# A change to a kernel

A Trainium2 kernel in raw Bass for eight cores. Each change is traced through the code before it is run; then its result is given, and at the end why.

## The inputs

From the reference program:

~~~python
D_MODEL = 1024
BATCH = 8
SEQ = 2048
DEPTH = 1
DEC_BATCH = 128
DEC_SEQ = 8
PAST_LEN = 16384
PAGE_SIZE = 128
D_A = D_MODEL
D_B = D_MODEL
K_A = 3
K_B = 31
PLE_DIM = 256
EPS = 1e-6
LN_EPS = 1e-5
SPLITS = [D_A, 2 * D_A, 3 * D_A, 4 * D_A,
          4 * D_A + D_B, 4 * D_A + 2 * D_B, 4 * D_A + 3 * D_B,
          4 * D_A + 3 * D_B + D_MODEL]
D_IN = 4 * D_A + 3 * D_B + 2 * D_MODEL
kernel_name = "hybrid_shortconv_conformer_conv_decoder_step"
def setup_inputs(seed: int = 0) -> dict:
    key = jax.random.key(seed)
    ks = jax.random.split(key, 24)
    f32 = jnp.float32
    def nrm(k, shape, scale):
        return jax.random.normal(k, shape, f32) * scale
    return {
        "x_prompt": nrm(ks[0], (BATCH, SEQ, D_MODEL), 1.0),
        "x_sample": nrm(ks[1], (DEC_BATCH, DEC_SEQ, D_MODEL), 1.0),
        "state_conv_a": nrm(ks[2], (DEPTH, DEC_BATCH, K_A - 1, D_A), 1.0),
        "state_conv_b": nrm(ks[3], (DEPTH, DEC_BATCH, K_B - 1, D_B), 0.5),
        "p_prompt": nrm(ks[4], (DEPTH, BATCH, SEQ, PLE_DIM), 1.0),
        "p_sample": nrm(ks[5], (DEPTH, DEC_BATCH, DEC_SEQ, PLE_DIM), 1.0),
        "g_mix": 1.0 + nrm(ks[6], (DEPTH, D_MODEL), 0.02),
        "w_in": nrm(ks[7], (DEPTH, D_MODEL, D_IN), D_MODEL ** -0.5),
        "w_conv_a": nrm(ks[8], (DEPTH, K_A, D_A), K_A ** -0.5),
        "w_out_a": nrm(ks[9], (DEPTH, D_A, D_MODEL), D_A ** -0.5),
        "w_conv_b": nrm(ks[10], (DEPTH, K_B, D_B), K_B ** -0.5),
        "b_conv_b": nrm(ks[11], (DEPTH, D_B), 0.02),
        "ln_g": 1.0 + nrm(ks[12], (DEPTH, D_B), 0.02),
        "ln_b": nrm(ks[13], (DEPTH, D_B), 0.02),
        "w_out_b": nrm(ks[14], (DEPTH, D_B, D_MODEL), D_B ** -0.5),
        "w_o": nrm(ks[15], (DEPTH, D_MODEL, D_MODEL), D_MODEL ** -0.5),
        "w_pe": nrm(ks[16], (DEPTH, PLE_DIM, D_MODEL), PLE_DIM ** -0.5),
        "g_ple": 1.0 + nrm(ks[17], (DEPTH, D_MODEL), 0.02),
        "w_pg": nrm(ks[18], (DEPTH, D_MODEL, D_MODEL), D_MODEL ** -0.5),
        "g_final": 1.0 + nrm(ks[19], (D_MODEL,), 0.02),
    }
~~~

## The kernel

This version passes the check below. Parts that the changes do not touch are left out, as marked.

~~~python
import contextlib
import numpy as np
import concourse.bass as bass
import concourse.mybir as mybir
from concourse.bass_utils import run_bass_kernel_spmd
F32 = mybir.dt.float32
BF16 = mybir.dt.bfloat16
AF = mybir.ActivationFunctionType
ALU = mybir.AluOpType
D = 1024
NCH = 8
EPS = 1e-6
LN_EPS = 1e-5
NTOK = 2176
NP = 1024
NS = 128
TM = NP + NS
NPH = 16
NCOL = 64
V_GMIX, V_GPLE, V_B2, V_LNG, V_LNB, V_WCA, V_MK = 0, 8, 16, 24, 32, 40, 64
NV = 66
BLOCKS = [
# ... lines 23 to 25 left out
W = 2 + NCOL
def token_rows():
    rows = []
    for b in BLOCKS:
        for ph in range(NPH):
            rows += [b["t0"] + NPH * i + ph for i in range(NCOL)]
    rows += list(range(2048, NTOK))
    return np.array(rows)
class Sched:
    def __init__(self, nc):
        self.nc = nc
        self.ops = []
        self.last_writer = {}
        self.readers = {}
        self.chan_count = {}
        self.alias = {}
    def add(self, eng, fn, reads=(), writes=(), dma=None):
        idx = len(self.ops)
        chan = eng if dma is None else ("dma", dma)
        writes = list(writes)
        over = writes + [a for w in writes for a in self.alias.get(w, [])]
        deps = set()
        for r in reads:
            w = self.last_writer.get(r)
            if w is not None:
                deps.add(w)
        for r in over:
            w = self.last_writer.get(r)
            if w is not None:
                deps.add(w)
            for rd in self.readers.get(r, {}).values():
                deps.add(rd)
        keep = set()
        for d in deps:
            o = self.ops[d]
            if o["chan"] == eng and dma is None:
                if eng == "pe":
                    continue
            keep.add(d)
        for r in reads:
            self.readers.setdefault(r, {})[chan] = idx
        for r in writes:
            self.last_writer[r] = idx
            self.readers[r] = {}
        seq = None
        if dma is not None:
            seq = self.chan_count.get(chan, 0) + 1
            self.chan_count[chan] = seq
        self.ops.append(dict(eng=eng, chan=chan, fn=fn, deps=keep, dma=dma, seq=seq,
                             signal=dma is not None))
        for d in keep:
            self.ops[d]["signal"] = True
        return idx
    def emit(self, final_wait_eng="sp"):
# ... lines 80 to 82 left out
        for o in ops:
            if o["dma"] is None and o["signal"]:
                cnt[o["chan"]] = cnt.get(o["chan"], 0) + 1
                o["seq"] = cnt[o["chan"]]
        chans = []
        for o in ops:
            if o["signal"] and o["chan"] not in chans:
                chans.append(o["chan"])
        with contextlib.ExitStack() as st:
            sems = {}
            for c in chans:
                nm = "s_" + (c if isinstance(c, str) else "d_" + str(c[1]))
                sems[c] = st.enter_context(nc.semaphore(nm))
            block = st.enter_context(nc.Block())
            final = {}
            for o in ops:
                if o["dma"] is not None:
                    final[o["chan"]] = o["seq"] * 16
            def run(engname, e):
                waited = {}
                for o in ops:
# ... lines 104 to 106 left out
                    for d in o["deps"]:
                        od = ops[d]
                        v = od["seq"] * (16 if od["dma"] is not None else 1)
                        if v > need.get(od["chan"], 0):
                            need[od["chan"]] = v
# ... lines 112 to 117 left out
                    if o["signal"]:
                        ins.then_inc(sems[o["chan"]], 16 if o["dma"] is not None else 1)
                if engname == final_wait_eng:
                    for c, v in final.items():
# ... lines 122 to 124 left out
            def _(e):
                run("pe", e)
            @block.scalar
            def _(e):
                run("act", e)
            @block.vector
            def _(e):
                run("dve", e)
            @block.gpsimd
            def _(e):
                run("pool", e)
            @block.sync
            def _(e):
                run("sp", e)
def build_program():
    nc = bass.Bass("TRN2", target_bir_lowering=False)
    def din(name, shape):
        return nc.dram_tensor(name, shape, F32, kind="ExternalInput").ap()
    def dout(name, shape):
        return nc.dram_tensor(name, shape, F32, kind="ExternalOutput").ap()
# ... lines 145 to 164 left out
    vd = [nc.dram_tensor(f"vd{i}", [NCH, NPH, 128, W], BF16).ap() for i, b in enumerate(BLOCKS)]
    vdn = nc.dram_tensor("vdn", [NCH, 8, 128, 16], BF16).ap()
    st_d = [nc.dram_tensor(f"st{i}", [2, NP + b["ns"]], F32).ap() for i, b in enumerate(BLOCKS)]
    with contextlib.ExitStack() as st:
        def sb(name, shape, dt):
            return st.enter_context(nc.sbuf_tensor("t_" + name, shape, dt))
        S = Sched(nc)
        places = {}
        class Region:
            def __init__(self, name, nbytes):
                self.name = name
                self.f = sb(name, [128, nbytes // 4], F32)
                self.b = self.f.bitcast(BF16)
                places[name] = []
            def at(self, lo, n, dt, res=(), group=None):
                size = 4 if dt == F32 else 2
                for r in res:
                    places[self.name].append((r, lo, lo + n * size, group or r))
                v = self.f if dt == F32 else self.b
                return v[:, lo // size:lo // size + n]
        def finish_alias():
            for lst in places.values():
                for r, lo, hi, g in lst:
                    S.alias.setdefault(r, [])
                    S.alias[r] += [r2 for r2, lo2, hi2, g2 in lst if lo < hi2 and lo2 < hi and g != g2]
        idb = sb("idb", [128, 128], BF16)
        onesq = sb("onesq", [128, 32], F32)
        vecs = sb("vecs", [128, NV], F32)
        mhalf = sb("mhalf", [128, 1], F32)
        halo_v = sb("halo_v", [128, NCH, NPH, 2], BF16)
        hista = sb("hista", [128, NCH, 32], F32)
        halo_s = sb("halo_s", [128, NCH, 2], F32)
        ssq = sb("ssq", [128, 64], F32)
        msq = sb("msq", [128, 64], F32)
        rsd = sb("rsd", [128, 64], F32)
        vkeep = [sb(f"vkeep{i}", [128, 160], F32) for i in range(2)]
        skeep = sb("skeep", [128, NCH, 34], F32)
        uT = sb("uT", [128, NCH, TM], BF16)
        NRING = 14
        ring = [sb(f"ring{i}", [128, D], BF16) for i in range(NRING)]
        YA = Region("ya", NCH * TM * 2)
        yaT = YA.b.rearrange("p (k n) -> p k n", k=NCH)
        for k in range(NCH):
            YA.at(k * TM * 2, TM, BF16, [f"ya{k}"])
        gfin = YA.at(0, D, F32, ["gfin"])
        gmixb = YA.at(4096, D, F32, ["gmixb"])
        pT = YA.at(8192, 2 * TM, BF16, ["pT"]).rearrange("p (q n) -> p q n", q=2)
        CB = Region("c", NCH * TM * 4)
        cbuf = CB.f.rearrange("p (k n) -> p k n", k=NCH)
        cbufb = CB.b.rearrange("p (k n) -> p k n", k=NCH)
        for k in range(NCH):
            o = k * TM * 4
            CB.at(o, TM, F32, [f"c{k}", f"c{k}s"], group=f"c{k}")
            CB.at(o, TM, BF16, [f"yb{k}"])
            CB.at(o + 2 * TM, TM, BF16, [f"m{k}"])
            CB.at(o, D, F32, [f"x{k}"])
        RB = NCOL * W * 2
        WR = Region("wr", 36864)
        R = [WR.at(RB * i, RB // 2, BF16, [f"R{i}_{s}" for s in range(3)], group=f"R{i}") for i in range(2)]
        o = 2 * RB
        RS = [WR.at(o + 2048 * i, D, BF16, [f"RS{i}h", f"RS{i}n"], group=f"RS{i}") for i in range(2)]
        o += 4096
        wcv = [WR.at(o + 4096 * i, 2 * D, BF16, [f"wcv{i}_0", f"wcv{i}_1"], group=f"wcv{i}") for i in range(2)]
        o += 8192
        wcs = [WR.at(o + 2048 * i, D, BF16, [f"wcs{i}"]) for i in range(2)]
        wo_t = [WR.at(2048 * k, D, BF16, [f"wo{k}"]) for k in range(NCH)]
        wpg_t = [WR.at(16384 + 2048 * k, D, BF16, [f"wpg{k}"]) for k in range(NCH)]
        wpe_t = [WR.at(32768 + 2048 * k, D, BF16, [f"wpe{k}"]) for k in range(2)]
        TA = Region("ta", 2 * TM * 4)
        tas = [TA.at(TM * 4 * i, TM, F32, [f"ta{i}"]) for i in range(2)]
        u2T = [TA.at(2048 * i, D, BF16, [f"u2T{i}"]).rearrange("p (k t) -> p k t", k=NCH) for i in range(2)]
        junk = TA.at(4096, D, BF16, ["junk"])
        NTMP = 6
        TP = Region("tmp", NTMP * TM * 4)
        tmp = [TP.at(TM * 4 * i, TM, F32, [f"tmp{i}"]) for i in range(NTMP)]
        Abuf = [TP.at(TM * 4 * i, D, F32, [f"A{i}"]) for i in range(2)]
        Bbuf = [TP.at(TM * 4 * (2 + i), D, F32, [f"B{i}_0", f"B{i}_1"], group=f"B{i}") for i in range(2)]
        ybuf = [TP.at(TM * 4 * (4 + i), D, F32, [f"yt{i}_0", f"yt{i}_1"], group=f"yt{i}") for i in range(2)]
        SX = 128 + NP + 32 + NS
        VB = NPH * W * 2
        XV = Region("xv", max(2 * SX * 4 + 2 * VB + 512, 4 * 4096))
        sext = [XV.at(SX * 4 * i, SX, F32, [f"sext{i}{q}" for q in ("", "l", "h", "g", "n")], group=f"sext{i}")
                for i in range(2)]
        vt = [XV.at(2 * SX * 4 + VB * i, VB // 2, BF16, [f"vt{i}a", f"vt{i}b", f"vt{i}h"], group=f"vt{i}")
              for i in range(2)]
        vn = [XV.at(2 * SX * 4 + 2 * VB + 256 * i, 128, BF16, [f"vn{i}"]) for i in range(2)]
        NXS = 4
        xs = [XV.at(4096 * i, D, F32, [f"xs{i}"]) for i in range(NXS)]
        AC = Region("acc", 2 * TM * 4)
        accs = AC.at(0, TM, F32, ["accs"])
        accq = AC.at(TM * 4, TM, F32, ["accq"])
        xb = [AC.at(2048 * i, D, BF16, [f"xb{i}"]) for i in range(2)]
        xn = [AC.at(4096 + 2048 * i, D, BF16, [f"xn{i}"]) for i in range(2)]
        finish_alias()
        ps = st.enter_context(nc.psum_tensor("ps", [128, 8, 512], F32))
        psb = ps.bitcast(BF16)
        psf = ps.rearrange("p b n -> p (b n)")
        tfree_list = list(range(NTMP))
        def talloc():
            while not tfree_list:
                assert pend or act_pend
                drain(0.01)
                if not tfree_list:
                    act_flush()
            k = tfree_list.pop(0)
            return tmp[k], f"tmp{k}"
        def tfree(r):
            tfree_list.append(int(r[3:]))
        WL = []
        def wcol(c0, j):
            return w_in[c0 * NCH + j, :, :]
        def plan_weights():
            def glu(j):
                return [wcol(5, j), wcol(4, j)]
            def s3w(j):
                return [wcol(2, j), wcol(1, j), wcol(3, j), wcol(0, j)]
            def s5a(j):
                return [wcol(7, j), w_oa[j, :, :]]
            def s5b(j):
                return [wcol(8, j), w_ob[j, :, :]]
# ... lines 285 to 299 left out
        def pump(maxn=4, after=()):
            n = 0
            while n < maxn and wst["nl"] < len(WL) and wst["nl"] - NRING < wst["nd"]:
                n += 1
                t = wst["nl"]
                wst["nl"] += 1
                k = t % NRING
                src = WL[t]
                S.add("pool", lambda e, k=k, src=src: e.dma_start(out=ring[k][:, :], in_=src),
                      reads=after, writes=[f"ring{k}"], dma=f"ring{k}")
        def wuse():
            t = wst["nu"]
            wst["nu"] += 1
            if t >= wst["nl"]:
                pump(NRING)
            assert t < wst["nl"]
            return t % NRING
        def wdone(n=1):
            wst["nd"] += n
            pump()
        stat_ctr = [0]
        def stat_col():
            c = stat_ctr[0] % 64
            stat_ctr[0] += 1
            return c
        def sq_sum(src_ap, src_res, n=D):
            c = stat_col()
            S.add("act", lambda e, c=c: e.activation(out=junk[:, 0:n], in_=src_ap, func=AF.Square,
                                                     accum_out=ssq[:, c:c + 1]),
                  reads=src_res, writes=["junk", f"ssq{c}"])
            return c
        def rs_of(cols, half=False):
            f = 4.0 if half else 1.0
            add, ares = f * EPS, []
            for c in cols:
                S.add("pool", lambda e, c=c, add=add: e.tensor_scalar(
                    out=msq[:, c:c + 1], in0=ssq[:, c:c + 1], scalar1=f / D, scalar2=add,
                    op0=ALU.mult, op1=ALU.add),
                    reads=[f"ssq{c}"] + ares, writes=[f"msq{c}"])
                add, ares = msq[:, c:c + 1], [f"msq{c}"]
            S.add("pool", lambda e, c=c: e.tensor_tensor(out=rsd[:, c:c + 1], in0=msq[:, c:c + 1],
                                                         in1=mhalf[:, 0:1], op=ALU.pow),
                  reads=[f"msq{c}", "mhalf"], writes=[f"rsd{c}"])
            return rsd[:, c:c + 1], f"rsd{c}"
        def rms_stats(src_ap, src_res, half=False):
            return rs_of([sq_sum(src_ap, src_res)], half)
        def vcol(off, j=0):
            return vecs[:, off + j:off + j + 1]
        def tiles_of(b):
            blk = BLOCKS[b]
            return [blk["row0"] + 128 * i for i in range((NP + blk["ns"]) // 128)]
        def next_count(t, nt, nn_all, nn):
            if nn >= nn_all:
                return 0
            return 2 if t == 1 and nn_all - nn > nt - t else 1
        XU = []
        for b in range(len(BLOCKS)):
# ... lines 357 to 366 left out
        def xload(upto):
            while xst["nl"] < min(upto, len(XU)):
                u = xst["nl"]
                xst["nl"] += 1
                k = u % NXS
                S.add("sp", lambda e, k=k, r=XU[u]: e.dma_start(out=xs[k], in_=x_d[r:r + 128, :]),
                      writes=[f"xs{k}"], dma=f"xs{k}")
        def xuse(row0):
            u = xst["nu"]
            xst["nu"] += 1
            assert XU[u] == row0 and u < xst["nl"], (u, row0, xst["nl"])
            return u
        def xdone(u):
            xst["done"].add(u)
            while xst["nd"] in xst["done"]:
                xst["nd"] += 1
            xload(min(xst["nd"] + NXS, xst["cap"]))
        pend = []
        def bg(cost, fn):
            pend.append((cost, fn))
        def drain(budget=99.0):
            while pend and budget > 0:
                c, fn = pend.pop(0)
                budget -= c
                fn()
        act_pend = []
        def act_flush():
            while act_pend:
                act_pend.pop(0)()
        S.add("sp", lambda e: e.dma_start(out=cbuf[:, 0, 0:D], in_=x_d[0:128, :]), writes=["x0"], dma="x0")
        S.add("pool", lambda e: e.dma_start(out=idb[:], in_=ident_d), writes=["idb"], dma="idb")
        S.add("sp", lambda e: e.dma_start(out=vecs[:], in_=vecs_d), writes=["vecs"], dma="vecs")
        for i in range(1, 8):
# ... lines 400 to 405 left out
        S.add("dve", lambda e: e.tensor_scalar(out=vecs[:, V_B2:V_B2 + 8], in0=vecs[:, V_B2:V_B2 + 8], scalar1=2.0,
                                               scalar2=None, op0=ALU.mult), reads=["vecs"], writes=["vecs"])
        S.add("act", lambda e: e.activation(out=ssq[:, 63:64], in_=onesq[:, 0:1], func=AF.Square),
              reads=["onesq"], writes=["ssq63"])
        S.add("act", lambda e: e.activation(out=ssq[:, 63:64], in_=onesq[:, 0:1], func=AF.Tanh),
              reads=["onesq"], writes=["ssq63"])
        pump(2)
        RESIDENT = []
        def plan_resident():
            for nm, t, src, nk in (("wo", wo_t, w_o, NCH), ("wpg", wpg_t, w_pg, NCH), ("wpe", wpe_t, w_pe, 2)):
                for k in range(nk):
                    RESIDENT.append(lambda nm=nm, t=t, src=src, k=k: S.add("pool", lambda e: e.dma_start(
                        out=t[k], in_=src[128 * k:128 * k + 128, :]),
                        writes=[f"{nm}{k}"], dma=f"{nm}{k}"))
                    if nm == "wpg":
                        act_scale.append(k)
        act_scale = []
        def resident(n):
            for _ in range(n):
                if RESIDENT:
                    RESIDENT.pop(0)()
        def scale_wpg(n):
            for _ in range(n):
                if act_scale and len(RESIDENT) <= 9 - act_scale[0]:
                    k = act_scale.pop(0)
                    S.add("act", lambda e, k=k: e.activation(out=wpg_t[k], in_=wpg_t[k], func=AF.Copy,
                                                             scale=vcol(V_GPLE, k)),
                          reads=[f"wpg{k}", "vecs"], writes=[f"wpg{k}"])
        def do_block(bi, blk):
            ns = blk["ns"]
            T = NP + ns
            TQ = T // 4
            last = bi == len(BLOCKS) - 1
            tiles = tiles_of(bi)
            nt = len(tiles)
            nxt = tiles_of(bi + 1) if not last else []
            nslot = 3 if not ns else 2
            nb = 2 if not ns else 3
            slot_ctr = [0]
            chunks = [(0, 512), (512, 1024)] + ([(1024, T)] if ns else [])
            def salloc():
                b = (slot_ctr[0] % nslot) * nb
                slot_ctr[0] += 1
                return b
            def pres(b):
                return [f"ps{b + i}" for i in range(nb)]
            def pf(b, lo=0, hi=T):
                return psf[:, 512 * b + lo:512 * b + hi]
            def mm(b, k_, k, lo, hi, src, res):
                S.add("pe", lambda e: e.matmul(
                    psf[:, 512 * b + lo:512 * b + hi], lhsT=ring[k_][:, 128 * k:128 * k + 128],
                    rhs=src[:, k, lo:hi], start=(k == 0), stop=(k == NCH - 1), skip_group_check=True),
                    reads=[f"ring{k_}"] + res, writes=[f"ps{b + lo // 512}"])
            def ures(lo, hi):
                return [f"uT{t}" for t in range(lo // 128, (hi + 127) // 128)]
            def unit_u():
                b, k_ = salloc(), wuse()
                for lo, hi in chunks:
                    for k in range(NCH):
                        mm(b, k_, k, lo, hi, uT, ures(lo, hi))
                wdone()
                return b
            def unit_w(src, sres):
                b, k_ = salloc(), wuse()
                for k in range(NCH):
                    for lo, hi in chunks:
                        mm(b, k_, k, lo, hi, src, [f"{sres}{k}"])
                wdone()
                return b
            def pv(a):
                return a.rearrange("p (h n) -> p h n", h=NPH)
            def wcv_load(j):
                v = j % 2
                S.add("pool", lambda e: e.dma_start(out=wcs[v][0:96, :], in_=w_cv[j, :, :]),
                      writes=[f"wcs{v}"], dma=f"wcs{v}")
                if ns:
                    S.add("pool", lambda e: e.dma_start(out=RS[v][0:80, :], in_=sbh_d[j, :, :]),
                          writes=[f"RS{v}h"], dma=f"RS{v}h")
            def wcv_spread(j):
                v = j % 2
                for c in range(2):
                    S.add("act", lambda e, c=c: e.activation(
                        out=wcv[v][0:96, :].rearrange("p (m c) -> p m c", c=2)[:, :, c], in_=wcs[v][0:96, :],
                        func=AF.Copy, scale=vecs[0:96, V_MK + c:V_MK + c + 1]),
                        reads=[f"wcs{v}", "vecs"], writes=[f"wcv{v}_{c}"])
                if ns:
                    S.add("pool", lambda e: e.tensor_scalar(
                        out=RS[v][0:80, :], in0=RS[v][0:80, :], scalar1=2.0, scalar2=None, op0=ALU.mult),
                        reads=[f"RS{v}h"], writes=[f"RS{v}h"])
# ... lines 495 to 545 left out
            def glu_tanh(j, b):
                tgs[j] = talloc()
                tg, tgr = tgs[j]
                S.add("act", lambda e: e.activation(out=tg[:, 0:T], in_=pf(b), func=AF.Tanh, scale=0.5),
                      reads=pres(b), writes=[tgr])
            def glu(j, mid=None):
                b = unit_u()
                glu_tanh(j, b)
                act_flush()
                if mid is not None:
                    mid()
                bv = unit_u()
                glu_evac(j, b, bv)
                drain(4.6)
# ... lines 560 to 577 left out
                def t2():
                    S.add("dve", lambda e: e.transpose(out=cbuf[:, j, 0:NP], in_=Z[:, 0:NP]),
                          reads=[Zr], writes=[f"c{j}"])
                    tfree(Zr)
                    if not ns:
                        act_pend.append(lambda: stat_sq(j))
                bg(1.3, t2)
            def conv_s(j):
                v = j % 2
                rr = [f"RS{v}h", f"RS{v}n", f"wcv{v}_0", f"wcv{v}_1"]
                for r in range(16):
                    for q in range(4):
                        g = 16 * q + r
                        rhs = RS[v][0:96, 16 * g:16 * g + 16]
                        S.add("pe", lambda e, r=r, q=q, g=g, rhs=rhs: e.matmul(
                            psf[32 * q:32 * q + 32, 3072 + 32 * r:3072 + 32 * r + 32],
                            lhsT=wcv[v][0:96, 32 * g:32 * g + 32],
# ... lines 595 to 604 left out
                def cp_():
                    S.add("act", lambda e: e.copy(
                        out=cbuf[:, j, NP:T].rearrange("p (t q) -> p t q", t=8),
                        in_=Z[:, 512:768].rearrange("p (t q) -> p t q", t=8)[:, :, 0:16]),
                        reads=[Zr], writes=[f"c{j}s"])
                    tfree(Zr)
                    bg(0, lambda: act_pend.append(lambda: stat_sq(j)))
                act_pend.append(cp_)
            def cres(j):
                return [f"c{j}"] + ([f"c{j}s"] if ns else [])
            def stat_sq(j):
                if j == 0:
                    S.add("act", lambda e: e.activation(out=accq[:, 0:T], in_=cbuf[:, j, 0:T], func=AF.Square,
                                                        bias=vcol(V_B2, j)),
                          reads=cres(j) + ["vecs"], writes=["accq"])
                else:
                    tq, tqr = talloc()
                    S.add("act", lambda e: e.activation(out=tq[:, 0:T], in_=cbuf[:, j, 0:T], func=AF.Square,
                                                        bias=vcol(V_B2, j)),
                          reads=cres(j) + ["vecs"], writes=[tqr])
                def acc():
                    if j == 0:
                        S.add("dve", lambda e: e.tensor_scalar(out=accs[:, 0:T], in0=cbuf[:, 0, 0:T],
                                                               scalar1=vcol(V_B2, 0), scalar2=None, op0=ALU.add),
                              reads=cres(0) + ["vecs"], writes=["accs"])
                    else:
                        S.add("dve", lambda e: e.scalar_tensor_tensor(
                            out=accs[:, 0:T], in0=cbuf[:, j, 0:T], scalar=vcol(V_B2, j), in1=accs[:, 0:T],
                            op0=ALU.add, op1=ALU.add),
                            reads=cres(j) + ["accs", "vecs"], writes=["accs"])
                def accs2():
                    S.add("dve", lambda e: e.tensor_tensor(out=accq[:, 0:T], in0=accq[:, 0:T], in1=tq[:, 0:T],
                                                           op=ALU.add),
                          reads=[tqr, "accq"], writes=["accq"])
                    tfree(tqr)
# ... lines 640 to 642 left out
            def s3_chunk(j, mid=None, mid2=None):
                x_ = j % 2
                F = sext[x_]
                sres = f"sext{x_}"
                bh = unit_u()
                th, thr = talloc()
                S.add("act", lambda e: e.copy(out=th[:, 0:T], in_=pf(bh)), reads=pres(bh), writes=[thr])
                S.add("act", lambda e: e.copy(out=F[:, 0:128].rearrange("p (r n) -> p r n", r=2)[:, :, 0:1],
                                              in_=halo_s[:, j, :].unsqueeze(2)),
                      reads=[f"halo_s{j}"], writes=[sres + "h"])
                if ns:
                    S.add("act", lambda e: e.copy(out=F[:, 1152:1184], in_=hista[:, j, :]),
                          reads=["hista"], writes=[sres + "g"])
                wcv_spread(j)
                act_flush()
                if mid2 is not None:
                    mid2()
                bc = unit_u()
# ... lines 661 to 668 left out
                tail = F[:, 128 + 14 * 64:1152].rearrange("p (r n) -> p r n", r=2)
                if mid is not None:
                    mid()
                drain(5.0)
                bz = unit_u()
                tz, tzr = talloc()
                S.add("act", lambda e: e.activation(out=tz[:, 0:T], in_=pf(bz), func=AF.Silu),
                      reads=pres(bz), writes=[tzr])
                S.add("act", lambda e: e.copy(out=F[:, 0:128].rearrange("p (r n) -> p r n", r=2)[:, :, 1:64],
                                              in_=tail[:, :, 0:63]),
                      reads=[sres], writes=[sres + "l"])
                if not last:
                    S.add("act", lambda e: e.copy(out=halo_s[:, j, :].unsqueeze(2), in_=tail[:, :, 63:64]),
                          reads=[sres], writes=[f"halo_s{j}"])
                else:
                    S.add("act", lambda e: e.copy(out=skeep[:, j, 0:2].unsqueeze(2), in_=tail[:, :, 63:64]),
                          reads=[sres], writes=[f"skeep{j}"])
                    S.add("act", lambda e: e.copy(out=skeep[:, j, 2:34], in_=F[:, 1280:1312]),
                          reads=[sres + "n"], writes=[f"skeep{j}n"])
                act_flush()
                if mid is not None and ns:
                    conv_s(7)
                bb = unit_u()
# ... lines 692 to 696 left out
                def tap(k, lo, hi, base, step, rr):
                    t2, t2r = hold[0]
                    src = F[:, base + step * k:base + step * k + hi - lo]
                    if k == 0:
                        S.add("dve", lambda e: e.tensor_scalar(out=t2[:, lo:hi], in0=src, scalar1=wt[0], scalar2=None,
                                                               op0=ALU.mult), reads=rr, writes=[t2r])
                    else:
                        S.add("dve", lambda e: e.scalar_tensor_tensor(
                            out=t2[:, lo:hi], in0=src, scalar=wt[k], in1=t2[:, lo:hi], op0=ALU.mult, op1=ALU.add),
                            reads=rr + [t2r], writes=[t2r])
                def taps(k):
                    if not hold:
                        hold.append(talloc())
                    tap(k, 0, NP, 0, 64, rres)
                    if ns:
                        tap(k, NP, T, 1152, 16, [sres + "n", sres + "g", "vecs"])
                def prod():
                    t2, t2r = hold[0]
                    S.add("dve", lambda e: e.tensor_tensor(out=yaT[:, j, 0:T], in0=t2[:, 0:T], in1=tz[:, 0:T],
                                                           op=ALU.mult),
                          reads=[t2r, tzr], writes=[f"ya{j}"])
                    tfree(t2r)
                    tfree(tzr)
# ... lines 720 to 722 left out
            def ln_stats():
                for q in range(4):
                    for b, src, nm in ((6, accs, "accs"), (7, accq, "accq")):
                        S.add("pe", lambda e, b=b, q=q, src=src: e.matmul(
                            ps[32 * q:32 * q + 32, b, 0:TQ], lhsT=onesq[:], rhs=src[:, TQ * q:TQ * q + TQ],
                            start=True, stop=True, tile_position=(0, 32 * q), skip_group_check=True),
                            reads=["onesq", nm], writes=[f"ps{b}"])
                tm, tmr = talloc()
                mean, var = tm[:, 0:TQ], tm[:, 288:288 + TQ]
                rn = tm[:, 576:576 + 2 * TQ].rearrange("p (w n) -> p w n", w=2)
                S.add("dve", lambda e: e.tensor_copy(out=mean, in_=ps[:, 6, 0:TQ]), reads=["ps6"], writes=[tmr])
                S.add("dve", lambda e: e.tensor_tensor(out=var, in0=mean, in1=mean, op=ALU.mult),
                      reads=[tmr], writes=[tmr + "v"])
                S.add("dve", lambda e: e.scalar_tensor_tensor(out=var, in0=ps[:, 7, 0:TQ], scalar=4.0 * LN_EPS, in1=var,
                                                              op0=ALU.add, op1=ALU.subtract),
                      reads=["ps7", tmr + "v"], writes=[tmr + "v"])
                S.add("act", lambda e: e.activation(out=var, in_=var, func=AF.Ln),
                      reads=[tmr + "v"], writes=[tmr + "v"])
                S.add("act", lambda e: e.activation(out=rn[:, 0], in_=var, func=AF.Exp, scale=-0.5),
                      reads=[tmr + "v"], writes=[tmr + "r"])
                S.add("dve", lambda e: e.scalar_tensor_tensor(out=rn[:, 1], in0=mean, scalar=-1.0, in1=rn[:, 0],
# ... lines 744 to 752 left out
            def s4_chunk(j):
                bz = unit_u()
                tb, tbr = talloc()
                S.add("act", lambda e: e.activation(out=tb[:, 0:T], in_=pf(bz), func=AF.Silu),
                      reads=pres(bz), writes=[tbr])
                return tb, tbr
            def s4_norm(j):
                tx, txr = talloc()
                S.add("dve", lambda e: e.scalar_tensor_tensor(
                    out=tx[:, 0:T], in0=cbuf[:, j, 0:T], scalar=vcol(V_B2, j), in1=accs[:, 0:T],
                    op0=ALU.add, op1=ALU.mult),
                    reads=cres(j) + ["accs", "vecs"], writes=[txr])
                S.add("dve", lambda e: e.tensor_tensor(out=tx[:, 0:T], in0=tx[:, 0:T], in1=accq[:, 0:T], op=ALU.add),
                      reads=[txr, "accq"], writes=[txr])
                S.add("act", lambda e: e.activation(out=tx[:, 0:T], in_=tx[:, 0:T], func=AF.Silu,
                                                    scale=vcol(V_LNG, j), bias=vcol(V_LNB, j)),
                      reads=[txr, "vecs"], writes=[txr])
                return tx, txr
            def s4_prod(j, t, x):
                S.add("dve", lambda e: e.tensor_tensor(out=cbufb[:, j, 0:T], in0=x[0][:, 0:T], in1=t[0][:, 0:T],
                                                       op=ALU.mult),
                      reads=[x[1], t[1]], writes=[f"yb{j}"])
                tfree(t[1])
                tfree(x[1])
            def s5_gate():
                bg_ = unit_u()
                tg, tgr = talloc()
                S.add("act", lambda e: e.activation(out=tg[:, 0:T], in_=pf(bg_), func=AF.Tanh, scale=0.5),
                      reads=pres(bg_), writes=[tgr])
                return tg, tgr
            def s5_stt(b, tg, tgr, dst, dstr):
                S.add("dve", lambda e: e.scalar_tensor_tensor(out=dst[:, 0:T], in0=tg[:, 0:T], scalar=1.0, in1=pf(b),
                                                              op0=ALU.add, op1=ALU.mult),
                      reads=pres(b) + [tgr], writes=[dstr])
            def s5_a(j, mid=None):
                tg, tgr = s5_gate()
                if mid is not None:
                    mid()
                b = unit_w(yaT, "ya")
                s5_stt(b, tg, tgr, tas[j % 2], f"ta{j % 2}")
                tfree(tgr)
            def s5_b(j):
                tg, tgr = s5_gate()
                b = unit_w(cbufb, "yb")
                s5_stt(b, tg, tgr, tg, tgr)
                S.add("dve", lambda e: e.tensor_tensor(out=cbufb[:, j, TM:TM + T], in0=tas[j % 2][:, 0:T],
                                                       in1=tg[:, 0:T], op=ALU.add),
                      reads=[f"ta{j % 2}", tgr], writes=[f"m{j}"])
                tfree(tgr)
            pair_ctr = [3]
            def palloc():
                p = pair_ctr[0] % 4
                pair_ctr[0] += 1
                return 2 * p
            def pr2(b):
                return [f"ps{b}", f"ps{b + 1}"]
            s6 = {}
            def h2(a):
                return a.rearrange("p (h m) -> p h m", h=2)
            def A_mm(t):
                b = palloc()
                for k in range(NCH):
                    for h in range(2):
                        S.add("pe", lambda e, h=h, k=k: e.matmul(
                            ps[:, b + h, :], lhsT=cbufb[:, k, TM + 128 * t:TM + 128 * t + 128],
                            rhs=wo_t[k][:, 512 * h:512 * h + 512],
                            start=(k == 0), stop=(k == NCH - 1)),
                            reads=[f"m{k}", f"wo{k}"], writes=[f"ps{b + h}"])
                s6["A", t] = b
            def A_stt(t):
                sl, b = t % 2, s6["A", t]
                u = xuse(tiles[t])
                S.add("dve", lambda e: e.scalar_tensor_tensor(
                    out=h2(Abuf[sl]), in0=ps[:, b:b + 2, :], scalar=0.5, in1=h2(xs[u % NXS]),
                    op0=ALU.mult, op1=ALU.add),
                    reads=pr2(b) + [f"xs{u % NXS}"], writes=[f"A{sl}"])
                xdone(u)
            def A_xb(t):
                sl = t % 2
                S.add("act", lambda e: e.copy(out=xb[sl], in_=Abuf[sl]), reads=[f"A{sl}"], writes=[f"xb{sl}"])
            def A_turn_dma(t):
                sl = t % 2
                S.add("sp", lambda e: e.dma_start_transpose(out=u2T[sl], in_=xb[sl]),
                      reads=[f"xb{sl}"], writes=[f"u2T{sl}"], dma=f"u2T{sl}")
            def A_turn_pe(t):
                sl = t % 2
                b = palloc()
                for k in range(NCH):
                    S.add("pe", lambda e, k=k: e.transpose(out=psb[:, b, k * 128:(k + 1) * 128],
                                                           in_=xb[sl][:, k * 128:(k + 1) * 128], identity=idb[:]),
                          reads=[f"xb{sl}", "idb"], writes=pr2(b))
                S.add("dve", lambda e: e.tensor_copy(out=u2T[sl], in_=psb[:, b, :].rearrange("p (k t) -> p k t", t=128)),
                      reads=pr2(b), writes=[f"u2T{sl}"])
            def A_sq(t):
                sl = t % 2
                s6["r2", t] = rms_stats(Abuf[sl], [f"A{sl}"], half=True)
            def pe_mm(t):
                b = palloc()
                for q in range(2):
                    for h in range(2):
                        S.add("pe", lambda e, h=h, q=q: e.matmul(
                            ps[:, b + h, :], lhsT=pT[:, q, 128 * t:128 * t + 128],
                            rhs=wpe_t[q][:, 512 * h:512 * h + 512],
                            start=(q == 0), stop=(q == 1)),
                            reads=["pT", f"wpe{q}"], writes=[f"ps{b + h}"])
                s6["pe", t] = b
            def pg_mm(t, halves=False):
                sl = t % 2
                b = palloc()
                order = [(k, h) for h in range(2) for k in range(NCH)] if halves else \
                    [(k, h) for k in range(NCH) for h in range(2)]
                for k, h in order:
                    S.add("pe", lambda e, h=h, k=k: e.matmul(
                        ps[:, b + h, :], lhsT=u2T[sl][:, k, :], rhs=wpg_t[k][:, 512 * h:512 * h + 512],
                        start=(k == 0), stop=(k == NCH - 1)),
                        reads=[f"u2T{sl}", f"wpg{k}"], writes=[f"ps{b + h}"])
                s6["pg", t] = b
            def cols(h):
                return (0, D) if h is None else (512 * h, 512 * h + 512)
            def rr(nm, h):
                return [nm + "_0", nm + "_1"] if h is None else [f"{nm}_{h}"]
            def pb(b, h):
                return pr2(b) if h is None else [f"ps{b + h}"]
            def G_tanh(t, h=None):
                sl, b = t % 2, s6["pg", t]
                ap, res = s6["r2", t]
                lo, hi = cols(h)
                S.add("act", lambda e: e.activation(out=Bbuf[sl][:, lo:hi], in_=psf[:, 512 * b + lo:512 * b + hi],
                                                    func=AF.Tanh, scale=ap),
                      reads=pb(b, h) + [res], writes=rr(f"B{sl}", h))
            def E1(t, h=None):
                sl, b = t % 2, s6["pe", t]
                lo, hi = cols(h)
                S.add("dve", lambda e: e.scalar_tensor_tensor(
                    out=Bbuf[sl][:, lo:hi], in0=Bbuf[sl][:, lo:hi], scalar=1.0, in1=psf[:, 512 * b + lo:512 * b + hi],
                    op0=ALU.add, op1=ALU.mult),
                    reads=pb(b, h) + rr(f"B{sl}", h), writes=rr(f"B{sl}", h))
            def E2(t, h=None):
                sl = t % 2
                lo, hi = cols(h)
                S.add("dve", lambda e: e.scalar_tensor_tensor(
                    out=Bbuf[sl][:, lo:hi], in0=Bbuf[sl][:, lo:hi], scalar=0.5, in1=Abuf[sl][:, lo:hi],
                    op0=ALU.mult, op1=ALU.add),
                    reads=rr(f"B{sl}", h) + [f"A{sl}"], writes=rr(f"B{sl}", h))
            def D_out(t, h=None, eng="sp"):
                sl = t % 2
                ap, res = s6["r3", t]
                lo, hi = cols(h)
                S.add("dve", lambda e: e.scalar_tensor_tensor(
                    out=ybuf[sl][:, lo:hi], in0=Bbuf[sl][:, lo:hi], scalar=ap, in1=gfin[:, lo:hi],
                    op0=ALU.mult, op1=ALU.mult),
                    reads=rr(f"B{sl}", h) + [res, "gfin"], writes=rr(f"yt{sl}", h))
                S.add(eng, lambda e: e.dma_start(out=y_d[tiles[t]:tiles[t] + 128, lo:hi], in_=ybuf[sl][:, lo:hi]),
                      reads=rr(f"yt{sl}", h), dma=f"yt{sl}" if h is None else f"yth{h}")
            def n_stats(n):
                u = xuse(nxt[n])
                s6["n", n] = (u, rms_stats(xs[u % NXS], [f"xs{u % NXS}"]))
            def n_turn(n):
                u, (ap, res) = s6["n", n]
                sl = n % 2
                S.add("dve", lambda e: e.scalar_tensor_tensor(
                    out=xn[sl], in0=xs[u % NXS], scalar=ap, in1=gmixb, op0=ALU.mult, op1=ALU.mult),
                    reads=[f"xs{u % NXS}", res, "gmixb"], writes=[f"xn{sl}"])
                xdone(u)
                S.add("sp", lambda e: e.dma_start_transpose(out=uT[:, :, 128 * n:128 * n + 128], in_=xn[sl]),
                      reads=[f"xn{sl}"], writes=[f"uT{n}"], dma=f"xn{sl}")
            def head():
                b3 = [salloc(), salloc(), salloc()]
                kw = [wuse(), wuse(), wuse()]
                def stats(t):
                    return rms_stats(cbuf[:, t, 0:D], [f"x{t}"])
                def scale(t, s):
                    S.add("dve", lambda e: e.tensor_scalar(out=xn[t % 2], in0=cbuf[:, t, 0:D], scalar1=s[0], scalar2=None,
                                                           op0=ALU.mult),
                          reads=[f"x{t}", s[1]], writes=[f"xn{t % 2}"])
                def turn(t):
                    b = 6 + t % 2
                    for k in range(NCH):
                        S.add("pe", lambda e, k=k: e.transpose(out=psb[:, b, k * 128:(k + 1) * 128],
                                                               in_=xn[t % 2][:, k * 128:(k + 1) * 128], identity=idb[:]),
                              reads=[f"xn{t % 2}", "idb"], writes=[f"ps{b}"])
                    S.add("dve", lambda e: e.tensor_tensor(
                        out=uT[:, :, 128 * t:128 * t + 128], in0=psb[:, b, :].rearrange("p (k t) -> p k t", t=128),
                        in1=vecs[:, V_GMIX:V_GMIX + 8].unsqueeze(2).to_broadcast([128, NCH, 128]), op=ALU.mult),
                        reads=[f"ps{b}", "vecs"], writes=[f"uT{t}"])
                def part(i, lo, hi):
                    for k in range(NCH):
                        mm(b3[i], kw[i], k, lo, hi, uT, ures(lo, hi))
# ... lines 941 to 977 left out
            for j in range(NCH):
                if j < 7:
                    s3_chunk(j, mid2=(lambda: conv_s(6)) if ns and j == 7 else None)
                    conv(j)
                    if j + 2 < NCH:
# ... lines 983 to 986 left out
            while pend or act_pend:
                act_flush()
                drain()
            if last:
                S.add("sp", lambda e: e.dma_start(out=sk_d, in_=skeep[:]),
                      reads=[f"skeep{j}" for j in range(NCH)] + [f"skeep{j}n" for j in range(NCH)], dma="sk")
# ... lines 993 to 1009 left out
            xload(min(xst["nd"] + NXS, xst["cap"]))
            if not last:
                S.add("sp", lambda e: e.dma_start(
                    out=hist_d.rearrange("s (h d) -> s h d", d=D),
                    in_=sbn_d.rearrange("s (h d) -> s h d", d=D)[:, 8:30, :]), dma="hist")
            for j in range(NCH):
                if j >= 2:
                    s5_a(j)
                s5_b(j)
                resident(2)
                scale_wpg(2)
                if j == 7:
                    pass
            resident(99)
            scale_wpg(99)
            S.add("sp", lambda e: e.dma_start(out=gfin, in_=gfin_d), writes=["gfin"], dma="gfin")
            if nxt:
                S.add("sp", lambda e: e.dma_start(out=gmixb, in_=gmixb_d), writes=["gmixb"], dma="gmixb")
            S.add("pool", lambda e, r0=blk["row0"]: e.dma_start(
                out=pT[:, :, 0:T], in_=pT_d[:, :, r0:r0 + T].rearrange("q p t -> p q t")),
                writes=["pT"], dma="pT")
            A_mm(0)
            A_mm(1)
            A_stt(0)
            A_xb(0)
            A_turn_pe(0)
            A_sq(0)
            nn = 0
            for t in range(nt):
                todo = list(range(nn, nn + next_count(t, nt, len(nxt), nn)))
                nn += len(todo)
                if t > 0:
                    G_tanh(t - 1)
                if t > 0:
                    E1(t - 1)
                    E2(t - 1)
                if t + 1 < nt:
                    A_stt(t + 1)
                for n in todo[:1]:
                    n_stats(n)
                if t + 1 < nt:
                    A_xb(t + 1)
                    A_turn_dma(t + 1)
                if t > 0:
                    s6["r3", t - 1] = rms_stats(Bbuf[(t - 1) % 2], [f"B{(t - 1) % 2}_0", f"B{(t - 1) % 2}_1"])
                if t + 1 < nt:
                    A_sq(t + 1)
                for n in todo[:1]:
                    n_turn(n)
                if t > 0:
                    D_out(t - 1)
                for n in todo[1:]:
                    n_stats(n)
                    n_turn(n)
                pe_mm(t)
                pg_mm(t, halves=(last and t == nt - 1))
                if t + 2 < nt:
                    A_mm(t + 2)
            t = nt - 1
            if last:
                sl = t % 2
                cs = []
                for h in range(2):
                    G_tanh(t, h)
                    E1(t, h)
                    E2(t, h)
                    cs.append(sq_sum(Bbuf[sl][:, 512 * h:512 * h + 512], [f"B{sl}_{h}"], 512))
                s6["r3", t] = rs_of(cs)
                D_out(t, 0, "sp")
                D_out(t, 1, "act")
            else:
                G_tanh(t)
                E1(t)
                E2(t)
                s6["r3", t] = rms_stats(Bbuf[t % 2], [f"B{t % 2}_0", f"B{t % 2}_1"])
                D_out(t)
            assert nn == len(nxt)
        for bi, blk in enumerate(BLOCKS):
            do_block(bi, blk)
        S.emit()
    return nc
_CACHE = {}
def kernel(x_prompt, x_sample, state_conv_a, state_conv_b, p_prompt, p_sample,
           g_mix, w_in, w_conv_a, w_out_a, w_conv_b, b_conv_b, ln_g, ln_b,
           w_out_b, w_o, w_pe, g_ple, w_pg, g_final):
    f = lambda a: np.ascontiguousarray(np.asarray(a, dtype=np.float32))
    x_prompt, x_sample = f(x_prompt), f(x_sample)
    state_conv_a, state_conv_b = f(state_conv_a), f(state_conv_b)
    p_prompt, p_sample = f(p_prompt), f(p_sample)
    NC = 8
    vecs = np.zeros((128, NV), np.float32)
    def fm(v):
        return f(v).reshape(8, 128).T
    vecs[:, V_GMIX:V_GMIX + 8] = fm(g_mix[0])
    vecs[:, V_GPLE:V_GPLE + 8] = fm(g_ple[0])
    vecs[:, V_B2:V_B2 + 8] = fm(b_conv_b[0])
    vecs[:, V_LNG:V_LNG + 8] = fm(ln_g[0])
    vecs[:, V_LNB:V_LNB + 8] = fm(ln_b[0])
    wca = f(w_conv_a[0])
    vecs[:, V_WCA:V_WCA + 24] = wca.reshape(3, 8, 128).transpose(2, 1, 0).reshape(128, 24)
    wcb = f(w_conv_b[0]).reshape(31, NCH, NCOL, 2)
    cv = np.zeros((NCH, 3, NPH, 2, NCOL, NPH), np.float32)
    for s in range(3):
        for pi in range(NPH):
            for po in range(NPH):
                d = NPH * (2 - s) + po - pi
                if 0 <= d < 31:
                    cv[:, s, pi, :, :, po] = wcb[30 - d].transpose(0, 2, 1)
# ... lines 1118 to 1120 left out
    def tiled(w):
        w = f(w)
        n = w.shape[1] // 128
        return np.ascontiguousarray(w.reshape(8, 128, n, 128).transpose(2, 1, 0, 3)).reshape(n, 128, D)
    def bcast(v):
        return np.ascontiguousarray(np.broadcast_to(f(v)[None, :], (128, D)))
# ... lines 1127 to 1139 left out
    for c in range(NC):
# ... lines 1141 to 1153 left out
        in_maps.append(m)
    if "nc" not in _CACHE:
        _CACHE["nc"] = build_program()
    res = run_bass_kernel_spmd(_CACHE["nc"], in_maps, core_ids=list(range(NC)))
    R = res.results
# ... lines 1159 to 1162 left out
    def sk(c):
        return R[c]["sk"].transpose(1, 0, 2).reshape(D, 34)
# ... lines 1165 to 1169 left out
    def nb(c):
        h = R[c]["hist"].reshape(16, 22, D)
        v = vk[c][:, 32:].reshape(D, 8, 16).transpose(2, 1, 0)
        return np.concatenate([h, v], axis=1)
# ... lines 1174 to 1177 left out
~~~

## The check

Each version is built for the chip and then run in the instruction-level simulator with its race detector on. The run must end, and the outputs must be finite and agree with the reference within bounds. A version can fail by a data race, a semaphore race, a deadlock, NaN or inf, wrong values, a read of memory that it has not written, or a refusal by the build. The simulator fills memory that was never written with NaN and refuses most reads of bytes that still belong to an earlier tile.

## Change 1, to the kernel above

~~~diff
--- before.py
+++ after.py
@@ -232,7 +232,7 @@
         wpe_t = [WR.at(32768 + 2048 * k, D, BF16, [f"wpe{k}"]) for k in range(2)]
         TA = Region("ta", 2 * TM * 4)
         tas = [TA.at(TM * 4 * i, TM, F32, [f"ta{i}"]) for i in range(2)]
-        u2T = [TA.at(2048 * i, D, BF16, [f"u2T{i}"]).rearrange("p (k t) -> p k t", k=NCH) for i in range(2)]
+        u2T = [TA.at(2048 * i, D, BF16, [f"u2T{i}_0", f"u2T{i}_1"], group=f"u2T{i}").rearrange("p (k t) -> p k t", k=NCH) for i in range(2)]
         junk = TA.at(4096, D, BF16, ["junk"])
         NTMP = 6
         TP = Region("tmp", NTMP * TM * 4)
@@ -799,7 +799,7 @@
                                                        in1=tg[:, 0:T], op=ALU.add),
                       reads=[f"ta{j % 2}", tgr], writes=[f"m{j}"])
                 tfree(tgr)
-            pair_ctr = [3]
+            pair_ctr = [2]
             def palloc():
                 p = pair_ctr[0] % 4
                 pair_ctr[0] += 1
@@ -833,7 +833,7 @@
             def A_turn_dma(t):
                 sl = t % 2
                 S.add("sp", lambda e: e.dma_start_transpose(out=u2T[sl], in_=xb[sl]),
-                      reads=[f"xb{sl}"], writes=[f"u2T{sl}"], dma=f"u2T{sl}")
+                      reads=[f"xb{sl}"], writes=[f"u2T{sl}_0", f"u2T{sl}_1"], dma=f"u2T{sl}")
             def A_turn_pe(t):
                 sl = t % 2
                 b = palloc()
@@ -841,8 +841,11 @@
                     S.add("pe", lambda e, k=k: e.transpose(out=psb[:, b, k * 128:(k + 1) * 128],
                                                            in_=xb[sl][:, k * 128:(k + 1) * 128], identity=idb[:]),
                           reads=[f"xb{sl}", "idb"], writes=pr2(b))
-                S.add("dve", lambda e: e.tensor_copy(out=u2T[sl], in_=psb[:, b, :].rearrange("p (k t) -> p k t", t=128)),
-                      reads=pr2(b), writes=[f"u2T{sl}"])
+                src = psb[:, b, :].rearrange("p (k t) -> p k t", t=128)
+                S.add("dve", lambda e: e.tensor_copy(out=u2T[sl][:, 0:4], in_=src[:, 0:4]),
+                      reads=pr2(b), writes=[f"u2T{sl}_0"])
+                S.add("act", lambda e: e.copy(out=u2T[sl][:, 4:8], in_=src[:, 4:8]),
+                      reads=pr2(b), writes=[f"u2T{sl}_1"])
             def A_sq(t):
                 sl = t % 2
                 s6["r2", t] = rms_stats(Abuf[sl], [f"A{sl}"], half=True)
@@ -865,7 +868,7 @@
                     S.add("pe", lambda e, h=h, k=k: e.matmul(
                         ps[:, b + h, :], lhsT=u2T[sl][:, k, :], rhs=wpg_t[k][:, 512 * h:512 * h + 512],
                         start=(k == 0), stop=(k == NCH - 1)),
-                        reads=[f"u2T{sl}", f"wpg{k}"], writes=[f"ps{b + h}"])
+                        reads=[f"u2T{sl}_{k // 4}", f"wpg{k}"], writes=[f"ps{b + h}"])
                 s6["pg", t] = b
             def cols(h):
                 return (0, D) if h is None else (512 * h, 512 * h + 512)
@@ -1049,14 +1052,15 @@
                     n_stats(n)
                 if t + 1 < nt:
                     A_xb(t + 1)
-                    A_turn_dma(t + 1)
+                    if t + 2 < nt:
+                        A_turn_dma(t + 1)
                 if t > 0:
                     s6["r3", t - 1] = rms_stats(Bbuf[(t - 1) % 2], [f"B{(t - 1) % 2}_0", f"B{(t - 1) % 2}_1"])
                 if t + 1 < nt:
                     A_sq(t + 1)
                 for n in todo[:1]:
                     n_turn(n)
-                if t > 0:
+                if t > 0 and not (last and t == nt - 1):
                     D_out(t - 1)
                 for n in todo[1:]:
                     n_stats(n)
@@ -1065,14 +1069,20 @@
                 pg_mm(t, halves=(last and t == nt - 1))
                 if t + 2 < nt:
                     A_mm(t + 2)
+                elif t + 2 == nt:
+                    A_turn_pe(t + 1)
             t = nt - 1
             if last:
                 sl = t % 2
                 cs = []
+                G_tanh(t, 0)
+                E1(t, 0)
+                E2(t, 0)
+                D_out(t - 1)
+                G_tanh(t, 1)
+                E1(t, 1)
+                E2(t, 1)
                 for h in range(2):
-                    G_tanh(t, h)
-                    E1(t, h)
-                    E2(t, h)
                     cs.append(sq_sum(Bbuf[sl][:, 512 * h:512 * h + 512], [f"B{sl}_{h}"], 512))
                 s6["r3", t] = rs_of(cs)
                 D_out(t, 0, "sp")
~~~

### Trace

1. The hunks, in order.
- `u2T`: same bytes (TA 0..2047 and 2048..4095), now two names per slot, `u2T{i}_0` and `u2T{i}_1`, in group `u2T{i}`.
- `pair_ctr` starts at 2 instead of 3; this shifts every PSUM pair that `palloc` returns.
- `A_turn_dma` writes both new names.
- `A_turn_pe`: the single DVE copy out of bank `b` becomes a DVE copy of `src[:, 0:4]` and an ACT copy of `src[:, 4:8]`, both with `reads=pr2(b)`.
- `pg_mm` reads `u2T{sl}_{k // 4}`.
- Loop: `A_turn_dma(t + 1)` is skipped at `t = nt-2`; `D_out(t - 1)` is skipped at the last trip of the last block; `A_turn_pe(t + 1)` is added at `t + 2 == nt`.
- Tail of the last block: `G_tanh/E1/E2` per half, `D_out(t - 1)` between the halves, both `sq_sum` afterwards.

2. Names and aliases. `finish_alias` joins overlapping places with `g != g2`. Both slots lie inside `ta0` (0..4607) and stop short of `junk` (4096 onward). Both new names therefore alias `ta0`, and the first write waits for the readers of `ta0` in `s5_b`. The two names share a group, so they do not alias each other. The DVE half covers bytes 0..1023 of the slot and the ACT half 1024..2047: disjoint in SBUF. `pg_mm` with k 0..3 reads name `_0`, k 4..7 reads `_1`, matching the writers. Does every tile get a writer? Tile 0 by `A_turn_pe(0)`, tiles 1..nt-2 by `A_turn_dma`, tile nt-1 by the new `A_turn_pe` at the end of trip nt-2, after `A_xb(t + 1)` of that trip. No unwritten read arises here.

3. PSUM pairs. `palloc` returns `2 * (ctr % 4)`. From 2: `A_mm(0)` bank 4, `A_mm(1)` 6, `A_turn_pe(0)` 0. Trip 0: `pe_mm` 2, `pg_mm` 4, `A_mm(2)` 6. Is bank 4 free? `A_stt(0)` is added before the loop. Bank 6: `A_stt(1)` is added early in trip 0. Trip 1: pe 0, pg 2, A(3) 4; `G_tanh(0)` (bank 4) and `E1(0)` (bank 2) are added at the top of trip 1, so the writes depend on them as readers. Three allocations per trip over four pairs keep this pattern, and `A_turn_pe(t + 1)` takes the place of `A_mm(t + 2)` in the count. For trip t the counter is 5+3t, 6+3t, 7+3t. With nt = 8: trip 6 takes pe 23→6, pg 24→0, turn 25→2; trip 7 takes pe 26→4, pg 27→6, and `E1(6)` on bank 6 is added before. With nt = 9: trip 7 takes 4, 6, turn 28→0; trip 8 takes pe 2, pg 4. No live pair is overwritten; the rotation closes.

4. The bank read in `A_turn_pe`. `ps` is `[128, 8, 512]` fp32 and `psb = ps.bitcast(BF16)`, so `psb[:, b, :]` is 1024 bf16 values, 2 KiB, exactly bank `b`. The eight transposes fill columns `k*128..k*128+127` of that bank on all 128 partitions. DVE reads bytes 0..1023, ACT bytes 1024..2047 of the same bank, both on all four quadrants. A bf16 PSUM read with an SBUF output is legal on either engine.

5. Does `Sched.add` order the two copies? For `reads` it adds only `self.last_writer.get(r)`. Readers are consulted only `for r in over`, the written names and their aliases.
- DVE copy: last writer of `ps0`, `ps1` is the eighth transpose; writes `u2T0_0`, alias `ta0`.
- ACT copy: the same transpose; writes `u2T0_1`, alias `ta0` only. The DVE copy is not the last writer of `u2T0_1` or `ta0`, because `self.last_writer[r] = idx` runs over `writes` and not over aliases. It is not a reader of either.
So no edge joins them. Both wait on the same `s_pe` value, incremented by the last transpose.

6. Neighbours on each engine at the first call. DVE: `A_stt(0)`, the copy, then `A_stt(1)`. ACT: `A_xb(0)`, the copy, then the Square of `A_sq(0)`. `A_xb(0)` waits on `A_stt(0)`, which precedes the DVE copy; the ACT copy has no wait on any DVE instruction at or after that copy. The DVE copy has no wait on the ACT copy either. Both engines are idle at that point, since the transposes needed `xb0` from `A_xb(0)`, and both are released by one increment. Parts of `emit` and `run` are left out; the printed lines form the waits from `o["deps"]` alone.

7. Is a read beside a read a fault? The Trainium skill, page "PSUM — Partial Sum Buffer", states that two different engines on one bank × quadrant at once raise `PSUM_COLLISION`, that a ScalarE read against a VectorE read is included, and that disjoint columns of the bank do not help; colliding readers mostly receive wrong data. Its rule is to guard by bank × quadrant and not by address. The two copies of step 4 match this case: a bank conflict on bank 0 at `A_turn_pe(0)` of block 0, and again on bank 2 or 0 at each later call, four calls in all with two blocks.

8. The remaining moves. `D_out(nt-2)` in the tail reads `B{sl}` of the other slot and `rsd` of `s6["r3", nt-2]`, set in trip nt-1; nothing rewrites that slot before it, and the 64 `stat_col` columns do not wrap in between. Its DMA keeps `yt{sl}`, apart from `yth0` and `yth1`. In the tail `G_tanh(t, h)` reads bank pg+h and `E1(t, h)` reads bank pe+h: different banks, and `E1` follows `G_tanh` through `B{sl}_{h}`. Each `sq_sum` waits on its `E2` through the same name.

9. Write after read on `u2T`. The new `A_turn_pe(nt-1)` writes slot (nt-1)%2, last read by `pg_mm(nt-3)` under `_0` and `_1`; each copy finds a PE reader under its own name and waits. `xb` of that slot is read by PE after `A_xb`, through `xb{sl}`. Every new wait points to an earlier `idx`, so no cycle forms. Semaphore `u2T{sl}` loses one DMA per block and `seq` is counted as added. In the non-last block `pe_mm` of trip 1 rewrites bank 0 only after both readers, recorded under `dve` and `act`.

10. Weighing. Steps 2, 3, 8 and 9 close on printed lines. Steps 5 to 7 do not: the DVE and ACT copies in `A_turn_pe` touch one PSUM bank with no dependency on any schedule, first in block 0 just before the tile loop. No build refusal comes earlier on the printed lines. The residual doubt is whether the race detector counts two reads on disjoint columns as a conflict. The forecast is a failure by PSUM bank conflict, a data race, at `A_turn_pe(0)`.

Verdict before the run: it fails with a data race (chance of passing: 14 in 100).

### Result

The version failed with a data race.

~~~text
PsumBankConflict: PSUM bank conflict (core 0): DVE READ(ps) and the earlier Activation READ(ps) both use PSUM bank 0, partitions 0-31, and nothing orders them: the earlier instruction is Activation instruction #150 and engine DVE is only synchronized with Activation instructions through #149.
Prior Instruction I-6764 : ACT TensorCopy out=[dt.bfloat16@t_ta_set+512:[[4608, 128], [1, 512]]] in=[dt.bfloat16@ps_set+512:[[8192, 128], [1, 512]]]  update:S[s_act]++1
Current Instruction I-7690 : DVE TensorCopy out=[dt.bfloat16@t_ta_set:[[4608, 128], [1, 512]]] in=[dt.bfloat16@ps_set:[[8192, 128], [1, 512]]]  update:S[s_dve]++1
~~~

## Trying a fix

Step 7, resting on step 5, found this: the message's ACT read at `ps_set+512` is the `src[:, 4:8]` copy, the DVE read at `ps_set` the `src[:, 0:4]` copy, bank 0. The second half needs its own bank; `palloc` already reserves `b + 1`.

~~~diff
--- before.py
+++ after.py
@@ -839,12 +839,13 @@
                 b = palloc()
                 for k in range(NCH):
-                    S.add("pe", lambda e, k=k: e.transpose(out=psb[:, b, k * 128:(k + 1) * 128],
+                    S.add("pe", lambda e, k=k: e.transpose(out=psb[:, b + k // 4, (k % 4) * 128:(k % 4 + 1) * 128],
                                                            in_=xb[sl][:, k * 128:(k + 1) * 128], identity=idb[:]),
-                          reads=[f"xb{sl}", "idb"], writes=pr2(b))
-                src = psb[:, b, :].rearrange("p (k t) -> p k t", t=128)
-                S.add("dve", lambda e: e.tensor_copy(out=u2T[sl][:, 0:4], in_=src[:, 0:4]),
-                      reads=pr2(b), writes=[f"u2T{sl}_0"])
-                S.add("act", lambda e: e.copy(out=u2T[sl][:, 4:8], in_=src[:, 4:8]),
-                      reads=pr2(b), writes=[f"u2T{sl}_1"])
+                          reads=[f"xb{sl}", "idb"], writes=[f"ps{b + k // 4}"])
+                lo4 = psb[:, b, 0:512].rearrange("p (k t) -> p k t", t=128)
+                hi4 = psb[:, b + 1, 0:512].rearrange("p (k t) -> p k t", t=128)
+                S.add("dve", lambda e: e.tensor_copy(out=u2T[sl][:, 0:4], in_=lo4),
+                      reads=[f"ps{b}"], writes=[f"u2T{sl}_0"])
+                S.add("act", lambda e: e.copy(out=u2T[sl][:, 4:8], in_=hi4),
+                      reads=[f"ps{b + 1}"], writes=[f"u2T{sl}_1"])
             def A_sq(t):
                 sl = t % 2
~~~

DVE reads only bank `b` and ACT only `b + 1`, so the copies need no mutual order; each waits for the fourth transpose into its bank. Both banks belong to the same `palloc` pair, so no space is added, and the next tenant's matmuls wait per bank on the recorded reader. The remaining risk is a fault in the reordered tail, which the early stop could have hidden; steps 8 and 9 hold on recount. Chance of passing: 88 in 100.

The patched version passed the check.

The run confirms that with one bank per half the check finds no fault, in the copies or the reordered tail; the patched version was not run on a chip. The patch cures the fault and adds no order between the copies: the split and every moved call stay, and it costs no pair, since `palloc` reserves two banks. The printed code shows no other place to mend. The moves were not tested one by one.

## Why change 1 failed

The deciding rule is from the Trainium skill, "PSUM — Partial Sum Buffer": two engines must not use one bank × quadrant at once, reads included. Before the change the lines were safe because the bank had one reader, the single DVE copy, and later writers waited for it. By that page a chip would be harmed when the reads overlap: status 1004 and wrong data.

The trace in hindsight. Steps 4, 5 and 7 decided it: one bank, no edge in `Sched.add`, and the rule; step 3 gave the bank number. The first result settles step 10's doubt: the detector counts two reads of disjoint columns as a conflict. The patched version keeps the moves of steps 3, 8 and 9, and the check found no second fault there. Step 6 leaned on partly left-out `emit` and `run`; the message confirms the missing wait. Step 7's "four calls in all with two blocks" and step 3's nt = 8 and 9 rested on the left-out `BLOCKS`; the failing run stopped at a bank 0 conflict and shows no later call. Step 1's shift of every PSUM pair does not hold for the last trip of a block: the added `A_turn_pe` takes one more pair, so `pe_mm` and `pg_mm` of that trip keep the pairs they had before the change.

To carry over. When one PSUM evacuation is split between VectorE and ScalarE, work out which bank each half reads, counting bytes at the view's dtype. If both fall in one bank and quadrant and the scheduler orders reads only after writers, the halves need separate banks, separate quadrants or an explicit edge. The same holds for any two of TensorE, VectorE and ScalarE that read or write one bank and quadrant with nothing to order them.
